# A change to a kernel

A Trainium2 kernel in Tile. Each change is traced through the code before it is run; then its result is given, and at the end why.

## The inputs

From the reference program:

~~~python
D_MODEL = 1024
BATCH = 1
SEQ = 256
DEPTH = 2
GRID_W = 64
CTX_LEN = 256
N_MIXERS = 2
N_LRU_LAYERS = (DEPTH + N_MIXERS - 1) // N_MIXERS
N_ATTN_LAYERS = DEPTH // N_MIXERS
D_RNN = D_MODEL
N_LRU_BLOCKS = 8
LRU_BLOCK = D_RNN // N_LRU_BLOCKS
CONV_W = 4
LRU_C = 8.0
HEAD_DIM = 64
N_HEADS = D_MODEL // HEAD_DIM
N_KV_HEADS = 4
KV_GROUP = N_HEADS // N_KV_HEADS
ROPE_THETA = 10000.0
Q_BLOCK = 128
N_EXPERTS = 16
N_EXPERT_GROUPS = 4
EXPERTS_PER_GROUP = N_EXPERTS // N_EXPERT_GROUPS
TOP_K = 2
EXPERT_FF = 512
N_MOD = 6
EPS = 1e-6
kernel_name = "hybrid_rglru_gqa_grouped_moe_dit"
~~~

The reference program's inputs, by name, type and shape:

~~~text
x: float32 [1, 256, 1024]
c: float32 [1, 1024]
ctx: float32 [1, 256, 1024]
c_ctx: float32 [1024]
ada_w: float32 [2, 1024, 6144]
ada_b: float32 [2, 6144]
norm_mix_w: float32 [2, 1024]
norm_ffn_w: float32 [2, 1024]
lru_in_w: float32 [1, 1024, 2048]
lru_conv_w: float32 [1, 4, 1024]
lru_conv_b: float32 [1, 1024]
lru_gate_a_w: float32 [1, 2, 8, 128, 128]
lru_gate_a_b: float32 [1, 2, 1024]
lru_gate_x_w: float32 [1, 2, 8, 128, 128]
lru_gate_x_b: float32 [1, 2, 1024]
lru_lambda: float32 [1, 2, 1024]
lru_out_w: float32 [1, 1024, 1024]
attn_qkv_w: float32 [1, 1024, 1536]
attn_q_norm_w: float32 [1, 64]
attn_k_norm_w: float32 [1, 64]
attn_o_w: float32 [1, 1024, 1024]
router_w: float32 [1024, 16]
router_b: float32 [16]
moe_w1: float32 [2, 16, 1024, 512]
moe_w3: float32 [2, 16, 1024, 512]
moe_w2: float32 [2, 16, 512, 1024]
~~~

## The kernel

This version passes the check below. Parts that the changes do not touch are left out, as marked.

~~~python
from contextlib import ExitStack
import concourse.bass as bass
import concourse.tile as tile
from concourse import mybir
from concourse._compat import with_exitstack
F32 = mybir.dt.float32
BF16 = mybir.dt.bfloat16
I32 = mybir.dt.int32
AF = mybir.ActivationFunctionType
ALU = mybir.AluOpType
AX = mybir.AxisListType
ET = mybir.EngineType
D = 1024
NK = 8
E = 16
FF = 512
EPS = 1e-6
NW = 6
FAR = 8192
C_ID, C_LT, C_IO, C_D2, C_D4 = 0, 128, 256, 384, 512
C_COS, C_SIN = 640, 768
C_LM = 896
C_P = 912
C_J = 913
C_CG = 916
C_N = 980
@with_exitstack
def hybrid_kernel(ctx: ExitStack, tc: tile.TileContext, x, c, ctxt, c_ctx, ada_w, ada_b, norm_mix_w, norm_ffn_w,
                  lru_in_w, lru_conv_w, lru_conv_b, lru_gate_a_w, lru_gate_a_b, lru_gate_x_w, lru_gate_x_b,
                  lru_lambda, lru_out_w, attn_qkv_w, attn_q_norm_w, attn_k_norm_w, attn_o_w,
                  router_w, router_b, moe_w1, moe_w3, moe_w2, cf, out, dbg=None):
    nc = tc.nc
    PSUM = bass.MemoryType.PSUM
    cp = ctx.enter_context(tc.tile_pool(name="const", bufs=1))
    wp = ctx.enter_context(tc.tile_pool(name="weights", bufs=NW))
    ps = ctx.enter_context(tc.tile_pool(name="psum", bufs=8, space=PSUM))
    dp = ctx.enter_context(tc.tile_pool(name="dram", bufs=1, space=bass.MemoryType.DRAM))
    def bank(name="bank"):
        return ps.tile([128, 512], F32, tag="bank", name=name)
    def show(name, ap):
        if dbg is not None and name in dbg:
            nc.gpsimd.dma_start(dbg[name], ap)
    jobs = []
    live = {}
    state = {"sent": 0}
    def kview(w, n0, n1):
        return w[:, n0:n1].rearrange("(k p) f -> p k f", p=128)
    def add_job(key, parts):
        jobs.append((key, parts))
    def send():
        if state["sent"] >= len(jobs):
            return
        key, parts = jobs[state["sent"]]
        state["sent"] += 1
        t = wp.tile([128, 4096], F32, tag="w", name="w")
        for lo, hi, src in parts:
            dst = t[:, lo:hi]
            nd = len(src.shape)
            if nd == 3:
                dst = dst.rearrange("p (a b) -> p a b", a=src.shape[1])
            nc.sync.dma_start(dst, src)
        live[key] = t
    def take(key):
        return live[key]
    def done(key):
        live.pop(key)
        send()
    def ada_job(i, n):
        add_job(("ada", i, n), [(0, 4096, kview(ada_w[i], n * 512, n * 512 + 512))])
    for n in range(4):
        ada_job(0, n)
    iw = lru_in_w[0]
    for h in range(2):
# ... lines 74 to 79 left out
            ])
        for n in range(4):
            ada_job(0, 4 + 4 * h + n)
    for n in range(4):
        ada_job(1, n)
    for h in range(2):
        add_job(("out", h), [(0, 4096, lru_out_w[0][h * 512:(h + 1) * 512].rearrange("(k p) f -> p k f", p=128))])
    for n in range(4, 12):
        ada_job(1, n)
    def moe_jobs(i):
        for e in range(E):
            add_job(("w1", i, e), [(0, 4096, kview(moe_w1[i][e], 0, FF))])
            add_job(("w3", i, e), [(0, 4096, kview(moe_w3[i][e], 0, FF))])
            add_job(("w2", i, e), [(0, 4096, moe_w2[i][e].rearrange("(k p) f -> p k f", p=128))])
    moe_jobs(0)
    for n in (2, 0, 1):
        add_job(("qkv", n), [(0, 4096, kview(attn_qkv_w[0], n * 512, n * 512 + 512))])
    for h in range(2):
        add_job(("o", h), [(0, 4096, attn_o_w[0][h * 512:(h + 1) * 512].rearrange("(k p) f -> p k f", p=128))])
    moe_jobs(1)
    cst = cp.tile([128, C_N], F32, name="cst")
    nc.scalar.dma_start(cst, cf)
    ident = cst[:, C_ID:C_ID + 128]
    crow = cp.tile([16, 128], F32, name="crow")
    nc.scalar.dma_start(crow[0:8, :], c_ctx.rearrange("(k p) -> k p", p=128))
    nc.scalar.dma_start(crow[8:16, :], c[0].rearrange("(k p) -> k p", p=128))
    xr = cp.tile([128, 4, D], F32, name="xr")
    nc.scalar.dma_start(xr[:, 0:2, :], ctxt[0].rearrange("(a p) d -> p a d", p=128))
    nc.scalar.dma_start(xr[:, 2:4, :], x[0].rearrange("(a p) d -> p a d", p=128))
    for _ in range(NW):
        send()
    v1 = cp.tile([128, 128], F32, name="v1")
    v2 = cp.tile([128, 128], F32, name="v2")
    nc.gpsimd.memset(v2, 0.0)
    def rows(t, at, src):
        n = src.shape[0]
        nc.scalar.dma_start(t[at:at + n, :], src)
# ... lines 117 to 124 left out
    rw = cp.tile([128, NK, E], F32, name="rw")
    nc.scalar.dma_start(rw, router_w.rearrange("(k p) e -> p k e", p=128))
    rb = cp.tile([128, E], F32, name="rb")
    nc.scalar.dma_start(rb, router_b.unsqueeze(0).to_broadcast([128, E]))
    qkw = cp.tile([128, 2, 64], F32, name="qkw")
    nc.scalar.dma_start(qkw[:, 0, :], attn_q_norm_w.to_broadcast([128, 64]))
    nc.scalar.dma_start(qkw[:, 1, :], attn_k_norm_w.to_broadcast([128, 64]))
    eps = cp.tile([128, 1], F32, name="eps")
    nc.vector.memset(eps, EPS)
    pt = bank()
    nc.tensor.transpose(pt[:, 0:16], crow, ident[0:16, 0:16])
    st = cp.tile([128, NK, 32], F32, name="st")
# ... lines 137 to 142 left out
    vt = cp.tile([128, 256], F32, name="vt")
# ... lines 144 to 147 left out
    lt_b = cp.tile([128, 128], BF16, name="lt_b")
    nc.vector.tensor_copy(lt_b, cst[:, C_LT:C_LT + 128])
    io_b = cp.tile([128, 128], BF16, name="io_b")
    nc.vector.tensor_copy(io_b, cst[:, C_IO:C_IO + 128])
    dup_b = cp.tile([128, 256], BF16, name="dup_b")
    nc.vector.tensor_copy(dup_b, cst[:, C_D2:C_D2 + 256])
    ones_b = cp.tile([128, 128], BF16, name="ones_b")
    nc.vector.memset(ones_b, 1.0)
    adT = [cp.tile([128, 48, 2], F32, name=f"adT{i}") for i in range(2)]
    adx = ctx.enter_context(tc.tile_pool(name="adx", bufs=2))
    def ada(i, n):
        w = take(("ada", i, n)).rearrange("p (k f) -> p k f", k=NK)
        pa = bank()
        for r in range(2):
            for g in range(4):
                nc.tensor.matmul(pa[32 * g:32 * g + 32, :], st[:, 4 * r + g, :], w[:, 4 * r + g, :],
                                 start=r == 0, stop=r == 1, skip_group_check=True, tile_position=(0, 32 * g))
        done(("ada", i, n))
        ra = adx.tile([128, 512], F32, tag="ra", name="ra")
        nc.scalar.activation(ra, pa, AF.Copy)
        pb = bank()
        for q in range(4):
            nc.tensor.transpose(pb[:, q * 128:(q + 1) * 128], ra[:, q * 128:(q + 1) * 128], ident)
        rs = adx.tile([128, 4, 2], F32, tag="rs", name="rs")
        nc.vector.tensor_reduce(rs, pb.rearrange("p (q g j) -> p q j g", q=4, g=4)[:, :, 0:2, :], AX.X, ALU.add)
        nc.vector.tensor_add(adT[i][:, 4 * n:4 * n + 4, :], rs,
                             adab[:, i * 48 + 4 * n:i * 48 + 4 * n + 4].unsqueeze(2).to_broadcast([128, 4, 2]))
    SH_M, SC_M, G_M, SH_F, SC_F, G_F = range(6)
    def vec(i, m):
        return adT[i][:, m * 8:m * 8 + 8, :]
    def scale_vec(i, m, gain0, name):
        t = cp.tile([128, NK, 2], F32, name=name)
        g = vt[:, gain0 + i * 8:gain0 + i * 8 + 8].unsqueeze(2).to_broadcast([128, NK, 2])
        nc.vector.scalar_tensor_tensor(t, vec(i, m), 1.0, g, ALU.add, ALU.mult)
        return t
    def spread(dst, v, j):
        for h in range(2):
            pb = bank()
            for k in range(4):
                nc.tensor.matmul(pb[:, k * 128:(k + 1) * 128], v[:, 4 * h + k, j:j + 1].to_broadcast([128, 128]),
                                 ident, start=True, stop=True)
            nc.scalar.activation(dst[:, h * 512:(h + 1) * 512], pb, AF.Copy)
    def rstds(pool, srcs, junk):
        n = len(srcs)
        ss = pool.tile([128, 4], F32, tag="ss", name="ss")
        for a, s in enumerate(srcs):
            nc.scalar.activation(junk, s, AF.Square, accum_out=ss[:, a:a + 1])
        nc.scalar.activation(ss[:, 0:n], ss[:, 0:n], AF.Sqrt, bias=eps, scale=1.0 / D)
        rr = pool.tile([128, 4], F32, tag="rr", name="rr")
        nc.vector.reciprocal(rr[:, 0:n], ss[:, 0:n])
        return rr
    def mixer_in(pool, i, hT):
        junk = pool.tile([128, D], F32, tag="junk", name="junk", bufs=1)
        rr = rstds(pool, [xr[:, a, :] for a in range(4)], junk)
        A = scale_vec(i, SC_M, 96, f"am{i}")
        B = vec(i, SH_M)
        for j in range(2):
            xn = pool.tile([128, 2, D], F32, tag="xn", name="xn")
            for a in range(2):
                nc.vector.tensor_scalar(xn[:, a, :], xr[:, 2 * j + a, :], rr[:, 2 * j + a:2 * j + a + 1], None, ALU.mult)
            for k in range(NK):
                pb = bank()
                for a in range(2):
                    nc.tensor.transpose(pb[:, a * 128:(a + 1) * 128], xn[:, a, k * 128:(k + 1) * 128], ident)
                dst = hT[:, k, j * 256:(j + 1) * 256]
                if k % 2:
                    nc.scalar.activation(dst, pb[:, 0:256], AF.Identity, bias=B[:, k, j:j + 1], scale=A[:, k, j:j + 1])
                else:
                    nc.vector.tensor_scalar(dst, pb[:, 0:256], A[:, k, j:j + 1], B[:, k, j:j + 1], ALU.mult, ALU.add)
    def residual(pool, i, m, chunk, pbs, gb):
        for h in range(2):
            sl = slice(h * 512, h * 512 + 512)
            t = pool.tile([128, 512], F32, tag="rt", name="rt")
            nc.vector.tensor_mul(t, pbs[h], gb[chunk // 2][:, sl])
            nc.vector.tensor_add(xr[:, chunk, sl], xr[:, chunk, sl], t)
    for n in range(4):
        ada(0, n)
    k8 = cp.tile([128, 16], F32, name="k8")
    k8n = cp.tile([128, 16], F32, name="k8n")
    k4 = cp.tile([128, 16], F32, name="k4")
    sw = cp.tile([128, 4, 16], F32, name="sw")
    def lambda_terms():
        nl, w, s, s2 = (sw[:, a, :] for a in range(4))
# ... lines 231 to 248 left out
    with tc.tile_pool(name="big0", bufs=1) as bp:
        hT = bp.tile([128, NK, 512], F32, name="hT")
        yT = bp.tile([128, NK, 512], F32, name="yT")
        with tc.tile_pool(name="n0", bufs=2) as n0:
            mixer_in(n0, 0, hT)
        show("hT0", hT)
        with tc.tile_pool(name="m0", bufs=1) as mp:
            upad = [mp.tile([128, 2, 260], F32, name=f"upad{a}") for a in range(2)]
            for a in range(2):
                nc.gpsimd.memset(upad[a], 0.0)
            def front(b):
                w = take(("in", b // 4)).rearrange("p (k f) -> p k f", k=NK)
                cs = slice((b % 4) * 128, (b % 4) * 128 + 128)
                pu = bank()
                for k in range(NK):
                    nc.tensor.matmul(pu, w[:, k, cs], hT[:, k, :], start=k == 0, stop=k == NK - 1)
                if b % 4 == 3:
                    done(("in", b // 4))
                up = upad[b % 2]
                nc.scalar.activation(up[:, :, 2:258], pu.rearrange("p (s t) -> p s t", s=2), AF.Copy)
                uc = mp.tile([128, 512], F32, tag="uc", name="uc", bufs=2)
                ucv = uc.rearrange("p (s t) -> p s t", s=2)
                nc.vector.tensor_scalar(ucv, up[:, :, 0:256], convw[:, b:b + 1], convb[:, b:b + 1], ALU.mult, ALU.add)
                for k in range(1, 4):
                    nc.vector.scalar_tensor_tensor(ucv, up[:, :, k:k + 256], convw[:, k * 8 + b:k * 8 + b + 1], ucv,
                                                   ALU.mult, ALU.add)
                return uc
            def gate_mm(b, uc):
                g = take("gates").rearrange("p (m d n e) -> p m d n e", m=2, d=2, n=8)
                r = {}
                for m in range(2):
                    for d in range(2):
                        pg = bank()
                        nc.tensor.matmul(pg, g[:, m, d, b, :], uc, start=True, stop=True)
                        t = mp.tile([128, 512], F32, tag=f"g{m}{d}", name=f"g{m}{d}")
                        bias = (gab, gxb)[m][:, d * 8 + b:d * 8 + b + 1]
                        nc.scalar.activation(t, pg, AF.Sigmoid, bias=bias)
                        r[m, d] = t
                if b == 7:
                    done("gates")
                return r
            def back(b, uc, r, pg):
                e = {}
                for d in range(2):
                    col = d * 8 + b
                    e[d] = mp.tile([128, 512], F32, tag=f"e{d}", name=f"e{d}")
                    nc.scalar.activation(e[d], r[0, d], AF.Exp, scale=k8n[:, col:col + 1])
                    nc.scalar.activation(r[0, d], r[0, d], AF.Tanh, scale=k4[:, col:col + 1])
                gl = mp.tile([128, 512], F32, tag="gl", name="gl")
                nc.scalar.activation(gl, pg, AF.Gelu_apprx_tanh)
                for d in range(2):
                    nc.scalar.activation(r[0, d], r[0, d], AF.Sqrt)
                hs = {}
                for d in range(2):
                    nc.vector.tensor_mul(r[1, d], r[1, d], uc)
                    nc.vector.scalar_tensor_tensor(r[0, d], e[d], 1.0, r[0, d], ALU.add, ALU.mult)
                    nc.vector.tensor_mul(r[1, d], r[1, d], r[0, d])
                    h = mp.tile([128, 512], F32, tag=f"h{d}", name=f"h{d}")
                    if d == 0:
                        nc.vector.tensor_tensor_scan(h, e[d], r[1, d], 0.0, ALU.mult, ALU.add)
                    else:
                        nc.vector.tensor_tensor_scan(h[:, 255::-1], e[d][:, 255::-1], r[1, d][:, 255::-1], 0.0,
                                                     ALU.mult, ALU.add)
                        nc.vector.tensor_tensor_scan(h[:, 511:255:-1], e[d][:, 511:255:-1], r[1, d][:, 511:255:-1],
                                                     h[:, 0:1], ALU.mult, ALU.add)
                    hs[d] = h
                nc.vector.tensor_add(hs[0], hs[0], hs[1])
                nc.vector.tensor_mul(yT[:, b, :], hs[0], gl)
            def gelu_mm(b):
                w = take(("ing", b // 4)).rearrange("p (k f) -> p k f", k=NK)
                cs = slice((b % 4) * 128, (b % 4) * 128 + 128)
                pg = bank()
                for k in range(NK):
                    nc.tensor.matmul(pg, w[:, k, cs], hT[:, k, :], start=k == 0, stop=k == NK - 1)
                if b % 4 == 3:
                    done(("ing", b // 4))
                return pg
            uc = front(0)
            for b in range(8):
                pg = gelu_mm(b)
                r = gate_mm(b, uc)
                nxt = front(b + 1) if b < 7 else None
                back(b, uc, r, pg)
                uc = nxt
                if b == 3:
                    for n in range(4, 8):
                        ada(0, n)
            for n in range(8, 12):
                ada(0, n)
        show("yT0", yT)
        with tc.tile_pool(name="o0", bufs=2) as op:
            gb = [op.tile([128, D], F32, name=f"gm{j}", bufs=1) for j in range(2)]
            for j in range(2):
                spread(gb[j], vec(0, G_M), j)
            for n in range(4):
                ada(1, n)
            for a in range(4):
                pbs = [bank(), bank()]
                for k in range(NK):
                    w = take(("out", k // 4)).rearrange("p (k f) -> p k f", k=4)
                    for h in range(2):
                        nc.tensor.matmul(pbs[h], yT[:, k, a * 128:(a + 1) * 128], w[:, k % 4, h * 512:(h + 1) * 512],
                                         start=k == 0, stop=k == NK - 1)
                residual(op, 0, G_M, a, pbs, gb)
            done(("out", 0))
            done(("out", 1))
    show("xr0", xr)
    def moe(i, chunks, filler):
        C = len(chunks)
        T = 128 * C
        conds = sorted({a // 2 for a in chunks})
        hr = dp.tile([T, D], F32, name=f"hr{i}")
        yr = dp.tile([2 * T, D], F32, name=f"yr{i}")
        rp = ctx2.enter_context(tc.tile_pool(name=f"route{i}", bufs=1))
        A = scale_vec(i, SC_F, 112, f"af{i}")
        lg = rp.tile([128, C, E], F32, name="lg")
        with tc.tile_pool(name=f"r{i}", bufs=2) as q:
            ab, bb = {}, {}
            for j in conds:
                ab[j] = q.tile([128, D], F32, name=f"ab{j}", bufs=1)
                bb[j] = q.tile([128, D], F32, name=f"bb{j}", bufs=1)
                spread(ab[j], A, j)
                spread(bb[j], vec(i, SH_F), j)
            junk = q.tile([128, D], F32, tag="junk", name="junk", bufs=1)
            rr = rstds(q, [xr[:, a, :] for a in chunks], junk)
            for n, a in enumerate(chunks):
                j = a // 2
                h = q.tile([128, D], F32, tag="h", name="h")
                nc.vector.scalar_tensor_tensor(h, xr[:, a, :], rr[:, n:n + 1], ab[j], ALU.mult, ALU.mult)
                nc.vector.tensor_add(h, h, bb[j])
                nc.scalar.dma_start(hr[n * 128:(n + 1) * 128, :], h)
                hT = q.tile([128, D], F32, tag="hT", name="hT")
# ... lines 381 to 394 left out
            def small(shape, name, dt=F32):
                return q.tile(shape, dt, name=name, bufs=1)
# ... lines 397 to 428 left out
            gk = ranks(gs, C, "k2")
            nc.vector.tensor_scalar(gk, gk, 0.5, None, ALU.is_lt)
            nc.vector.tensor_mul(m.rearrange("p (n i) -> p n i", i=4), m.rearrange("p (n i) -> p n i", i=4),
                                 gk.unsqueeze(2).to_broadcast([128, G4, 4]))
            mb = small([128, C * E], "mb", BF16)
            nc.vector.tensor_copy(mb, m)
            pp = bank()
            for n in range(C):
                nc.tensor.matmul(pp[:, n * E:(n + 1) * E], lt_b, mb[:, n * E:(n + 1) * E], start=True, stop=n == 0)
                for n2 in range(n):
                    nc.tensor.matmul(pp[:, n * E:(n + 1) * E], ones_b, mb[:, n2 * E:(n2 + 1) * E], start=False,
                                     stop=n2 == n - 1)
            pcn = bank()
            for n in range(C):
                nc.tensor.matmul(pcn[:, 0:E], ones_b, mb[:, n * E:(n + 1) * E], start=n == 0, stop=n == C - 1)
            cn = rp.tile([128, E], I32, name="cn")
            nc.vector.tensor_copy(cn, pcn[:, 0:E])
            show(f"cn{i}", cn)
            ps1 = rp.tile([128, C * E], F32, name="ps1")
            nc.vector.scalar_tensor_tensor(ps1, pp[:, 0:C * E], 1.0, m, ALU.add, ALU.mult)
            nc.vector.tensor_mul(pm, pf, m)
            nc.vector.tensor_reduce(mx, pm.rearrange("p (c e) -> p c e", c=C), AX.X, ALU.add)
            nc.vector.reciprocal(mx, mx)
            gate = small([128, C, E], "gate")
            nc.vector.tensor_mul(gate, pm.rearrange("p (c e) -> p c e", c=C), mx.unsqueeze(2).to_broadcast([128, C, E]))
            V = rp.tile([128, C, E, 6], BF16, name="V")
            cg = cst[:, C_CG:C_CG + C * E].rearrange("p (c e) -> p c e", c=C)
            nc.vector.tensor_copy(V[:, :, :, 0], cst[:, C_P:C_P + 1].unsqueeze(2).to_broadcast([128, C, E]))
            nc.vector.tensor_copy(V[:, :, :, 1], cg)
            nc.vector.scalar_tensor_tensor(V[:, :, :, 2], rk.rearrange("p (c e) -> p c e", c=C), float(C), cg,
                                           ALU.mult, ALU.add)
            for s in range(3):
                nc.vector.tensor_copy(V[:, :, :, 3 + s], gate)
                if s < 2:
                    nc.vector.tensor_sub(gate, gate, V[:, :, :, 3 + s])
        ps1v = ps1.rearrange("p (c e) -> p c e", c=C)
        wk = ctx2.enter_context(tc.tile_pool(name=f"moe{i}", bufs=2))
        def lists(e0, ne, b, pool, tag):
            pr = bank()
            for e in range(e0, e0 + ne):
                for n in range(C):
                    oh = wk.tile([128, 128], BF16, tag="oh", name="oh", bufs=4)
                    if b == 0:
                        nc.vector.tensor_scalar(oh, io_b, ps1v[:, n, e:e + 1], None, ALU.is_equal)
                    else:
                        nc.vector.tensor_scalar(oh, io_b, 128.0 * b, ps1v[:, n, e:e + 1], ALU.add, ALU.is_equal)
                    nc.tensor.matmul(pr[:, (e - e0) * 6:(e - e0) * 6 + 6], oh, V[:, n, e, :], start=n == 0, stop=n == C - 1)
            w = ne * 6
            r1 = wk.tile([128, w], BF16, tag=f"r1{tag}", name="r1")
            nc.vector.tensor_copy(r1, pr[:, 0:w])
            p2 = bank()
            for v in range(2):
                nc.tensor.matmul(p2[:, v * w:(v + 1) * w], dup_b[:, v * 128:(v + 1) * 128], r1, start=True, stop=True)
            r = wk.tile([128, 3, ne, 6], F32, tag=f"r{tag}", name="r")
            nc.vector.tensor_copy(r[:, 0].rearrange("p e c -> p (e c)"), r1)
            nc.vector.tensor_copy(r[:, 1:3].rearrange("p v e c -> p (v e c)"), p2[:, 0:2 * w])
            gi = pool.tile([128, ne], I32, tag=f"gi{tag}", name="gi")
            f = wk.tile([128, 3, ne], F32, tag=f"f{tag}", name="f")
            nc.vector.scalar_tensor_tensor(f[:, 0], r[:, 0, :, 1], 128.0, r[:, 0, :, 0], ALU.mult, ALU.add)
            nc.vector.tensor_scalar(gi, f[:, 0], float(FAR), None, ALU.add)
            yi = pool.tile([128, 3, ne], I32, tag=f"yi{tag}", name="yi")
            nc.vector.scalar_tensor_tensor(f, r[:, :, :, 2], 128.0, r[:, :, :, 0], ALU.mult, ALU.add)
            for v in range(3):
                nc.vector.tensor_scalar(yi[:, v], f[:, v], float(1 << v), cst[:, C_J + v:C_J + v + 1], ALU.mult, ALU.add)
            gt = pool.tile([128, 3, ne], F32, tag=f"gt{tag}", name="gt")
            nc.vector.tensor_add(gt, r[:, :, :, 5], r[:, :, :, 4])
            nc.vector.tensor_add(gt, gt, r[:, :, :, 3])
            return gi, yi, gt
        NX = 3
        xg = [wk.tile([128, D], F32, name=f"xg{a}", bufs=1) for a in range(NX + 1)]
        for a in range(NX + 1):
            nc.gpsimd.memset(xg[a], 0.0)
        def gather(dst, idx):
            nc.gpsimd.indirect_dma_start(out=dst, out_offset=None, in_=hr[:, :],
                                         in_offset=bass.IndirectOffsetOnAxis(ap=idx, axis=0),
                                         bounds_check=T - 1, oob_is_err=False)
        def turn(src, tag):
            hT = wk.tile([128, NK, 128], F32, tag=tag, name="hTe")
            for s in range(2):
                pb = bank()
                for k in range(4):
                    kk = 4 * s + k
                    nc.tensor.transpose(pb[:, k * 128:(k + 1) * 128], src[:, kk * 128:(kk + 1) * 128], ident)
                dst = hT[:, 4 * s:4 * s + 4, :].rearrange("p k t -> p (k t)")
                if s == 0:
                    nc.vector.tensor_copy(dst, pb)
                else:
                    nc.scalar.activation(dst, pb, AF.Copy)
            return hT
        def block(v, hT, W1, W3, W2, gt, yi):
            G = 1 << v
            Tn = 128 // G
            fg = FF // G
            nq = 4 // G
            p1, p3 = bank(), bank()
            for pw, W in ((p1, W1), (p3, W3)):
                for k in range(NK):
                    for g in range(G):
                        nc.tensor.matmul(pw[g * Tn:(g + 1) * Tn, 0:fg], hT[:, k, 0:Tn], W[:, k, g * fg:(g + 1) * fg],
                                         start=k == 0, stop=k == NK - 1, skip_group_check=True)
            s = wk.tile([128, FF], F32, tag="s", name="s")
            nc.scalar.activation(s[:, 0:fg], p1[:, 0:fg], AF.Silu)
            nc.vector.tensor_mul(s[:, 0:fg], s[:, 0:fg], p3[:, 0:fg])
            pa = bank()
            for q in range(nq):
                nc.tensor.transpose(pa[:, q * 128:(q + 1) * 128], s[:, q * 128:(q + 1) * 128], ident)
            aT = wk.tile([128, 512], F32, tag="aT", name="aT")
            nc.vector.tensor_copy(aT[:, 0:fg], pa[:, 0:fg])
            y = wk.tile([128, D], F32, tag="y", name="y")
            dg = D // G
            for h in range(2 if G == 1 else 1):
                py = bank()
                wd = min(dg, 512)
                for f in range(4):
                    g, q = divmod(f, nq)
                    for j in range(G):
                        nc.tensor.matmul(py[j * Tn:(j + 1) * Tn, 0:wd], aT[:, q * 128 + g * Tn:q * 128 + (g + 1) * Tn],
                                         W2[:, f, j * dg + h * 512:j * dg + h * 512 + wd],
                                         start=f == 0, stop=f == 3, skip_group_check=True)
                nc.scalar.activation(y[:, h * 512:h * 512 + wd], py[:, 0:wd], AF.Copy, scale=gt)
            nc.gpsimd.indirect_dma_start(out=yr[:, :].rearrange("r (g f) -> (r g) f", g=G),
                                         out_offset=bass.IndirectOffsetOnAxis(ap=yi, axis=0),
                                         in_=y[:, 0:dg], in_offset=None, bounds_check=2 * T * G - 1, oob_is_err=False)
        def pick(n, base, vs, hT, Ws, gt, yi, e):
            if len(vs) == 1:
                block(vs[0], hT, *Ws, gt[:, vs[0], e:e + 1], yi[:, vs[0], e:e + 1])
                return
            v = vs[0]
            with tc.If(n > base + (64 >> v)) as cmp:
                block(v, hT, *Ws, gt[:, v, e:e + 1], yi[:, v, e:e + 1])
            with cmp.Else():
                pick(n, base, vs[1:], hT, Ws, gt, yi, e)
        NG = 4
        info = {}
        for g in range(1):
            info[g] = lists(g * NG, NG, 0, rp, f"g{g}")
        for e in range(2):
            gather(xg[e % NX], info[e // NG][0][:, e % NG:e % NG + 1])
        hTs = {0: turn(xg[0], "hTe")}
        engines = [ET.PE, ET.Activation, ET.DVE, ET.Pool]
        for e in range(E):
            gi, yi, gt = info[e // NG]
            el = e % NG
            if e + 2 < E:
                if (e + 2) // NG not in info:
                    info[(e + 2) // NG] = lists((e + 2) // NG * NG, NG, 0, rp, f"g{(e + 2) // NG}")
                gather(xg[(e + 2) % NX], info[(e + 2) // NG][0][:, (e + 2) % NG:(e + 2) % NG + 1])
            if e + 1 < E:
                hTs[e + 1] = turn(xg[(e + 1) % NX], "hTe")
            Ws = [take((w, i, e)).rearrange("p (k f) -> p k f", k=n) for w, n in (("w1", 8), ("w3", 8), ("w2", 4))]
            n = nc.values_load(cn[0:1, e:e + 1], engines=engines, min_val=0, max_val=T)
            with tc.If(n > 0):
                pick(n, 0, [0, 1, 2], hTs.pop(e), Ws, gt, yi, el)
                def more(b):
                    with tc.If(n > 128 * b):
                        gi2, yi2, gt2 = lists(e, 1, b, wk, "x")
                        gather(xg[NX], gi2[:, 0:1])
                        hT2 = turn(xg[NX], "hTx")
                        pick(n, 128 * b, [0, 1, 2] if b == 1 else [0], hT2, Ws, gt2, yi2, 0)
                        if b + 1 < C:
                            more(b + 1)
                more(1)
            for w in ("w1", "w3", "w2"):
                done((w, i, e))
        with tc.tile_pool(name=f"fin{i}", bufs=2) as q:
            gf = {}
            for j in conds:
                gf[j] = q.tile([128, D], F32, name=f"gf{j}", bufs=1)
                spread(gf[j], vec(i, G_F), j)
            for n, a in enumerate(chunks):
                yy = q.tile([128, 2, D], F32, tag="yy", name="yy")
# ... lines 600 to 604 left out
                if i == 1:
                    nc.sync.dma_start(out[0, n * 128:(n + 1) * 128, :], xr[:, a, :])
    with ExitStack() as ctx2:
        moe(0, [0, 1, 2, 3], lambda: [ada(1, n) for n in range(4, 12)])
    show("xr1", xr)
    with tc.tile_pool(name="big1", bufs=1) as bp:
        kT = bp.tile([128, 4, 512], F32, name="kT")
        vv = bp.tile([128, 4, 256], F32, name="vv")
        qT = bp.tile([128, 8, 256], F32, name="qT")
        oT = bp.tile([128, 8, 256], F32, name="oT")
        with tc.tile_pool(name="a1", bufs=2) as ap:
            hT = ap.tile([128, NK, 512], F32, name="hT1", bufs=1)
            with tc.tile_pool(name="n1", bufs=1) as n1:
                mixer_in(n1, 1, hT)
            rope = ap.tile([128, 2, 2, 2, 64], F32, name="rope", bufs=1)
            for m in range(2):
                for n in range(2):
                    cos = cst[:, C_COS + n * 64:C_COS + n * 64 + 64]
# ... lines 623 to 628 left out
            def project(key, chunk_list):
                w = take(key).rearrange("p (k f) -> p k f", k=NK)
                res = []
                for a in chunk_list:
                    pb = bank()
                    for k in range(NK):
                        nc.tensor.matmul(pb, hT[:, k, a * 128:(a + 1) * 128], w[:, k, :], start=k == 0, stop=k == NK - 1)
                    res.append(pb)
                done(key)
                return res
            def head_rstd(pbs, nh):
                n = len(pbs)
                ss = ap.tile([128, n, nh], F32, tag=f"hs{nh}", name="hss", bufs=1)
                for a, pb in enumerate(pbs):
                    sq = ap.tile([128, 512], F32, tag="sq", name="sq")
                    nc.scalar.activation(sq[:, 0:nh * 64], pb[:, 0:nh * 64], AF.Square)
                    nc.vector.tensor_reduce(ss[:, a, :], sq[:, 0:nh * 64].rearrange("p (h f) -> p h f", f=64), AX.X, ALU.add)
                nc.scalar.activation(ss, ss, AF.Sqrt, bias=eps, scale=1.0 / 64)
                nc.vector.reciprocal(ss, ss)
                return ss
            def rotate(dst, qn, m, n, nh):
                co = rope[:, m, n, 0, :].unsqueeze(1).to_broadcast([128, nh, 64])
                nc.vector.tensor_mul(dst, qn, co)
                dv = qn.rearrange("p h (a t f) -> p h a t f", a=2, t=2)
                sv = rope[:, m, n, 1, :].rearrange("p (a t f) -> p a t f", a=2, t=2)
                tmp = ap.tile([128, 512], F32, tag="rtmp", name="rtmp")
                tv = tmp[:, 0:nh * 64].rearrange("p (h a t f) -> p h a t f", a=2, t=2, f=16)
                for t in range(2):
                    for a2 in range(2):
                        nc.vector.tensor_mul(tv[:, :, a2, t, :], dv[:, :, a2, 1 - t, :],
                                             sv[:, a2, t, :].unsqueeze(1).to_broadcast([128, nh, 16]))
                nc.vector.tensor_add(dst, dst, tmp[:, 0:nh * 64].rearrange("p (h f) -> p h f", f=64))
            kvs = project(("qkv", 2), range(4))
            rs = head_rstd(kvs, 4)
            for a in range(4):
                nc.scalar.activation(vv[:, a, :], kvs[a][:, 256:512], AF.Copy)
                kn = ap.tile([128, 4, 64], F32, tag="kn", name="kn")
                nc.vector.tensor_mul(kn, kvs[a][:, 0:256].rearrange("p (h f) -> p h f", f=64),
                                     rs[:, a, :].unsqueeze(2).to_broadcast([128, 4, 64]))
                kd = ap.tile([128, 4, 2, 64], F32, tag="kd", name="kd")
                if a < 2:
                    nc.vector.tensor_mul(kd[:, :, 0, :], kn, qkw[:, 1, :].unsqueeze(1).to_broadcast([128, 4, 64]))
                else:
                    rotate(kd[:, :, 0, :], kn, 1, a - 2, 4)
                nc.vector.tensor_copy(kd[:, :, 1, :], kd[:, :, 0, :])
                pb = bank()
                for h in range(4):
                    nc.tensor.transpose(pb[:, h * 128:(h + 1) * 128], kd[:, h, :, :].rearrange("p b f -> p (b f)"), ident)
                nc.scalar.activation(kT[:, :, a * 128:(a + 1) * 128], pb.rearrange("p (h t) -> p h t", h=4), AF.Copy)
            show("kT", kT)
            for half in range(2):
                qs = project(("qkv", half), (2, 3))
                rs = head_rstd(qs, 8)
                for n in range(2):
                    qn = ap.tile([128, 8, 64], F32, tag="qn", name="qn")
                    nc.vector.tensor_mul(qn, qs[n].rearrange("p (h f) -> p h f", f=64),
                                         rs[:, n, :].unsqueeze(2).to_broadcast([128, 8, 64]))
                    qq = ap.tile([128, 8, 64], F32, tag="qq", name="qq")
                    rotate(qq, qn, 0, n, 8)
                    pb = bank()
                    for h in range(4):
                        nc.tensor.transpose(pb[:, h * 128:(h + 1) * 128],
                                            qq[:, 2 * h:2 * h + 2, :].rearrange("p b f -> p (b f)"), ident)
                    nc.scalar.activation(qT[:, half * 4:half * 4 + 4, n * 128:(n + 1) * 128],
                                         pb.rearrange("p (h t) -> p h t", h=4), AF.Copy)
            show("qT", qT)
        with tc.tile_pool(name="a2", bufs=2) as ap:
            for pr in range(8):
                kv = pr // 2
                pT = {}
                for u in range(2):
                    lo = 64 * u
                    pt_ = ap.tile([128, 4, 256], F32, tag=f"pT{u}", name="pT")
                    for n in range(2):
                        sb = bank()
                        nc.tensor.matmul(sb, qT[lo:lo + 64, pr, n * 128:(n + 1) * 128], kT[lo:lo + 64, kv, :],
                                         start=True, stop=True)
                        mx = ap.tile([128, 2], F32, tag="mx", name="mx")
                        nc.vector.tensor_reduce(mx[:, 0:1], sb, AX.X, ALU.max)
                        nc.vector.tensor_scalar(mx[:, 0:1], mx[:, 0:1], -0.125, None, ALU.mult)
                        pe = ap.tile([128, 512], F32, tag="pe", name="pe")
                        nc.scalar.activation(pe, sb, AF.Exp, bias=mx[:, 0:1], scale=0.125, accum_out=mx[:, 1:2])
                        nc.vector.reciprocal(mx[:, 1:2], mx[:, 1:2])
                        nc.vector.tensor_scalar(pe, pe, mx[:, 1:2], None, ALU.mult)
                        tb = bank()
                        for s in range(4):
                            nc.tensor.transpose(tb[:, s * 128:(s + 1) * 128], pe[:, s * 128:(s + 1) * 128], ident)
                        nc.vector.tensor_copy(pt_[:, :, n * 128:(n + 1) * 128], tb.rearrange("p (s t) -> p s t", s=4))
                    pT[u] = pt_
                ob = bank()
                for s in range(4):
                    for u in range(2):
                        nc.tensor.matmul(ob[64 * u:64 * u + 64, 0:256], vv[:, s, kv * 64:kv * 64 + 64], pT[u][:, s, :],
                                         start=s == 0, stop=s == 3, skip_group_check=True)
                nc.scalar.activation(oT[:, pr, :], ob[:, 0:256], AF.Copy)
            show("oT", oT)
            gb = [None, ap.tile([128, D], F32, name="gm_1", bufs=1)]
            spread(gb[1], vec(1, G_M), 1)
            for n in range(2):
                pbs = [bank(), bank()]
                for k in range(NK):
                    w = take(("o", k // 4)).rearrange("p (k f) -> p k f", k=4)
                    for h in range(2):
                        nc.tensor.matmul(pbs[h], oT[:, k, n * 128:(n + 1) * 128], w[:, k % 4, h * 512:(h + 1) * 512],
                                         start=k == 0, stop=k == NK - 1)
                residual(ap, 1, G_M, 2 + n, pbs, gb)
            done(("o", 0))
            done(("o", 1))
    show("xr2", xr)
    with ExitStack() as ctx2:
        moe(1, [2, 3], lambda: None)
def _constants():
    import numpy as np
    a = np.zeros((128, C_N), np.float32)
    i = np.arange(128)
    a[:, C_ID:C_ID + 128] = np.eye(128)
    a[:, C_LT:C_LT + 128] = i[:, None] < i[None, :]
    a[:, C_IO:C_IO + 128] = i + 1
    a[:, C_D2:C_D2 + 128] = i[:, None] == i[None, :] % 64
    a[:, C_D4:C_D4 + 128] = i[:, None] == i[None, :] % 32
    half = np.float32(16)
    inv = np.float32(10000.0) ** (-np.arange(16, dtype=np.float32) / half)
    t = np.arange(256)
    for ax, pos in enumerate((t // 64, t % 64)):
        ang = pos.astype(np.float32)[:, None] * inv
        for n in range(2):
            co, si = np.cos(ang[n * 128:n * 128 + 128]), np.sin(ang[n * 128:n * 128 + 128])
            at = C_COS + n * 64 + ax * 32
            a[:, at:at + 16] = co
            a[:, at + 16:at + 32] = co
            at = C_SIN + n * 64 + ax * 32
            a[:, at:at + 16] = -si
            a[:, at + 16:at + 32] = si
    e = np.arange(4)
    a[:, C_LM:C_LM + 16] = (e[None, :] < e[:, None]).reshape(-1)
    a[:, C_P] = i
    for v in range(3):
        a[:, C_J + v] = FAR * (1 << v) + i // (128 >> v)
    a[:, C_CG:C_CG + 64] = np.repeat(np.arange(4) - FAR // 128, 16)
    return a
_INS = ['x', 'c', 'ctx', 'c_ctx', 'ada_w', 'ada_b', 'norm_mix_w', 'norm_ffn_w', 'lru_in_w', 'lru_conv_w', 'lru_conv_b',
        'lru_gate_a_w', 'lru_gate_a_b', 'lru_gate_x_w', 'lru_gate_x_b', 'lru_lambda', 'lru_out_w', 'attn_qkv_w',
        'attn_q_norm_w', 'attn_k_norm_w', 'attn_o_w', 'router_w', 'router_b', 'moe_w1', 'moe_w3', 'moe_w2']
_OUTS = [((1, 256, 1024), 'float32')]
def kernel(**inputs):
# ... lines 774 to 780 left out
    for name in _INS + ['consts']:
        a = _constants() if name == 'consts' else _np.ascontiguousarray(inputs[name])
        arrays[f"in_{name}_dram"] = a
        args.append(nc.dram_tensor(f"in_{name}_dram", a.shape, _mybir.dt.from_np(a.dtype), kind="ExternalInput").ap())
    for i, (shape, dtype) in enumerate(_OUTS):
        dt = _mybir.dt.from_np(_np.dtype(dtype))
        args.append(nc.dram_tensor(f"out_{i}_dram", shape, dt, kind="ExternalOutput").ap())
# ... lines 788 to 793 left out
~~~

## The check

Each version is built for the chip and then run in the instruction-level simulator with its race detector on. The run must end, and the outputs must be finite and agree with the reference within bounds. A version can fail by a data race, a semaphore race, a deadlock, NaN or inf, wrong values, a read of memory that it has not written, or a refusal by the build. The simulator fills memory that was never written with NaN and refuses most reads of bytes that still belong to an earlier tile. Tile gives a tile its slot at its first write; tiles of one tag take their slots in the order in which the code first writes them, while other ready work may be reordered; a deadlock over slots is found when the kernel is built.

## Change 1, to the kernel above

~~~diff
--- before.py
+++ after.py
@@ -15,7 +15,7 @@
 E = 16
 FF = 512
 EPS = 1e-6
-NW = 6
+NW = 7
 FAR = 8192
 C_ID, C_LT, C_IO, C_D2, C_D4 = 0, 128, 256, 384, 512
 C_COS, C_SIN = 640, 768
@@ -80,11 +80,9 @@
             ])
         for n in range(4):
             ada_job(0, 4 + 4 * h + n)
-    for n in range(4):
-        ada_job(1, n)
     for h in range(2):
         add_job(("out", h), [(0, 4096, lru_out_w[0][h * 512:(h + 1) * 512].rearrange("(k p) f -> p k f", p=128))])
-    for n in range(4, 12):
+    for n in range(4):
         ada_job(1, n)
     def moe_jobs(i):
         for e in range(E):
@@ -92,10 +90,14 @@
             add_job(("w3", i, e), [(0, 4096, kview(moe_w3[i][e], 0, FF))])
             add_job(("w2", i, e), [(0, 4096, moe_w2[i][e].rearrange("(k p) f -> p k f", p=128))])
     moe_jobs(0)
+    for n in range(4, 10):
+        ada_job(1, n)
     for n in (2, 0, 1):
         add_job(("qkv", n), [(0, 4096, kview(attn_qkv_w[0], n * 512, n * 512 + 512))])
     for h in range(2):
         add_job(("o", h), [(0, 4096, attn_o_w[0][h * 512:(h + 1) * 512].rearrange("(k p) f -> p k f", p=128))])
+    for n in range(10, 12):
+        ada_job(1, n)
     moe_jobs(1)
     cst = cp.tile([128, C_N], F32, name="cst")
     nc.scalar.dma_start(cst, cf)
@@ -328,20 +330,17 @@
                 pg = gelu_mm(b)
                 r = gate_mm(b, uc)
                 nxt = front(b + 1) if b < 7 else None
+                if b < 6:
+                    ada(0, 4 + b)
                 back(b, uc, r, pg)
                 uc = nxt
-                if b == 3:
-                    for n in range(4, 8):
-                        ada(0, n)
-            for n in range(8, 12):
+            for n in range(10, 12):
                 ada(0, n)
         show("yT0", yT)
         with tc.tile_pool(name="o0", bufs=2) as op:
             gb = [op.tile([128, D], F32, name=f"gm{j}", bufs=1) for j in range(2)]
             for j in range(2):
                 spread(gb[j], vec(0, G_M), j)
-            for n in range(4):
-                ada(1, n)
             for a in range(4):
                 pbs = [bank(), bank()]
                 for k in range(NK):
@@ -462,7 +461,8 @@
                 if s < 2:
                     nc.vector.tensor_sub(gate, gate, V[:, :, :, 3 + s])
         ps1v = ps1.rearrange("p (c e) -> p c e", c=C)
-        wk = ctx2.enter_context(tc.tile_pool(name=f"moe{i}", bufs=2))
+        work = ExitStack()
+        wk = work.enter_context(tc.tile_pool(name=f"moe{i}", bufs=2))
         def lists(e0, ne, b, pool, tag):
             pr = bank()
             for e in range(e0, e0 + ne):
@@ -515,20 +515,23 @@
                 else:
                     nc.scalar.activation(dst, pb, AF.Copy)
             return hT
-        def block(v, hT, W1, W3, W2, gt, yi):
+        def up(v, hT, W1, W3, s):
             G = 1 << v
             Tn = 128 // G
             fg = FF // G
-            nq = 4 // G
             p1, p3 = bank(), bank()
             for pw, W in ((p1, W1), (p3, W3)):
                 for k in range(NK):
                     for g in range(G):
                         nc.tensor.matmul(pw[g * Tn:(g + 1) * Tn, 0:fg], hT[:, k, 0:Tn], W[:, k, g * fg:(g + 1) * fg],
                                          start=k == 0, stop=k == NK - 1, skip_group_check=True)
-            s = wk.tile([128, FF], F32, tag="s", name="s")
             nc.scalar.activation(s[:, 0:fg], p1[:, 0:fg], AF.Silu)
             nc.vector.tensor_mul(s[:, 0:fg], s[:, 0:fg], p3[:, 0:fg])
+        def down(v, s, W2, gt, yi):
+            G = 1 << v
+            Tn = 128 // G
+            fg = FF // G
+            nq = 4 // G
             pa = bank()
             for q in range(nq):
                 nc.tensor.transpose(pa[:, q * 128:(q + 1) * 128], s[:, q * 128:(q + 1) * 128], ident)
@@ -549,15 +552,14 @@
             nc.gpsimd.indirect_dma_start(out=yr[:, :].rearrange("r (g f) -> (r g) f", g=G),
                                          out_offset=bass.IndirectOffsetOnAxis(ap=yi, axis=0),
                                          in_=y[:, 0:dg], in_offset=None, bounds_check=2 * T * G - 1, oob_is_err=False)
-        def pick(n, base, vs, hT, Ws, gt, yi, e):
+        def pick(n, base, vs, fn):
             if len(vs) == 1:
-                block(vs[0], hT, *Ws, gt[:, vs[0], e:e + 1], yi[:, vs[0], e:e + 1])
+                fn(vs[0])
                 return
-            v = vs[0]
-            with tc.If(n > base + (64 >> v)) as cmp:
-                block(v, hT, *Ws, gt[:, v, e:e + 1], yi[:, v, e:e + 1])
+            with tc.If(n > base + (64 >> vs[0])) as cmp:
+                fn(vs[0])
             with cmp.Else():
-                pick(n, base, vs[1:], hT, Ws, gt, yi, e)
+                pick(n, base, vs[1:], fn)
         NG = 4
         info = {}
         for g in range(1):
@@ -573,23 +575,32 @@
                 if (e + 2) // NG not in info:
                     info[(e + 2) // NG] = lists((e + 2) // NG * NG, NG, 0, rp, f"g{(e + 2) // NG}")
                 gather(xg[(e + 2) % NX], info[(e + 2) // NG][0][:, (e + 2) % NG:(e + 2) % NG + 1])
+            W1, W3, W2 = [take((w, i, e)).rearrange("p (k f) -> p k f", k=n) for w, n in (("w1", 8), ("w3", 8), ("w2", 4))]
+            n = nc.values_load(cn[0:1, e:e + 1], engines=engines, min_val=0, max_val=T)
+            hT = hTs.pop(e)
+            s = wk.tile([128, FF], F32, tag="s", name="s")
+            with tc.If(n > 0):
+                pick(n, 0, [0, 1, 2], lambda v: up(v, hT, W1, W3, s))
             if e + 1 < E:
                 hTs[e + 1] = turn(xg[(e + 1) % NX], "hTe")
-            Ws = [take((w, i, e)).rearrange("p (k f) -> p k f", k=n) for w, n in (("w1", 8), ("w3", 8), ("w2", 4))]
-            n = nc.values_load(cn[0:1, e:e + 1], engines=engines, min_val=0, max_val=T)
             with tc.If(n > 0):
-                pick(n, 0, [0, 1, 2], hTs.pop(e), Ws, gt, yi, el)
+                pick(n, 0, [0, 1, 2], lambda v: down(v, s, W2, gt[:, v, el:el + 1], yi[:, v, el:el + 1]))
                 def more(b):
                     with tc.If(n > 128 * b):
                         gi2, yi2, gt2 = lists(e, 1, b, wk, "x")
                         gather(xg[NX], gi2[:, 0:1])
                         hT2 = turn(xg[NX], "hTx")
-                        pick(n, 128 * b, [0, 1, 2] if b == 1 else [0], hT2, Ws, gt2, yi2, 0)
+                        def both(v):
+                            s2 = wk.tile([128, FF], F32, tag="s", name="s")
+                            up(v, hT2, W1, W3, s2)
+                            down(v, s2, W2, gt2[:, v, 0:1], yi2[:, v, 0:1])
+                        pick(n, 128 * b, [0, 1, 2] if b == 1 else [0], both)
                         if b + 1 < C:
                             more(b + 1)
                 more(1)
             for w in ("w1", "w3", "w2"):
                 done((w, i, e))
+        work.close()
         with tc.tile_pool(name=f"fin{i}", bufs=2) as q:
             gf = {}
             for j in conds:
@@ -605,17 +616,20 @@
                 if i == 1:
                     nc.sync.dma_start(out[0, n * 128:(n + 1) * 128, :], xr[:, a, :])
     with ExitStack() as ctx2:
-        moe(0, [0, 1, 2, 3], lambda: [ada(1, n) for n in range(4, 12)])
+        moe(0, [0, 1, 2, 3], lambda: [ada(1, n) for n in range(4)])
+    for n in range(4, 10):
+        ada(1, n)
     show("xr1", xr)
     with tc.tile_pool(name="big1", bufs=1) as bp:
         kT = bp.tile([128, 4, 512], F32, name="kT")
         vv = bp.tile([128, 4, 256], F32, name="vv")
         qT = bp.tile([128, 8, 256], F32, name="qT")
-        oT = bp.tile([128, 8, 256], F32, name="oT")
-        with tc.tile_pool(name="a1", bufs=2) as ap:
-            hT = ap.tile([128, NK, 512], F32, name="hT1", bufs=1)
-            with tc.tile_pool(name="n1", bufs=1) as n1:
+        with ExitStack() as actx:
+            hp = actx.enter_context(tc.tile_pool(name="h1", bufs=1))
+            hT = hp.tile([128, NK, 512], F32, name="hT1")
+            with tc.tile_pool(name="n1", bufs=2) as n1:
                 mixer_in(n1, 1, hT)
+            ap = actx.enter_context(tc.tile_pool(name="a1", bufs=2))
             rope = ap.tile([128, 2, 2, 2, 64], F32, name="rope", bufs=1)
             for m in range(2):
                 for n in range(2):
@@ -693,34 +707,49 @@
                                          pb.rearrange("p (h t) -> p h t", h=4), AF.Copy)
             show("qT", qT)
         with tc.tile_pool(name="a2", bufs=2) as ap:
-            for pr in range(8):
+            oT = ap.tile([128, 8, 256], F32, name="oT", bufs=1)
+            pT, pes = {}, {}
+            def score(pr, u, n):
+                lo = 64 * u
+                sb = bank()
+                nc.tensor.matmul(sb, qT[lo:lo + 64, pr, n * 128:(n + 1) * 128], kT[lo:lo + 64, pr // 2, :],
+                                 start=True, stop=True)
+                mx = ap.tile([128, 2], F32, tag="mx", name="mx", bufs=4)
+                nc.vector.tensor_reduce(mx[:, 0:1], sb, AX.X, ALU.max)
+                nc.vector.tensor_scalar(mx[:, 0:1], mx[:, 0:1], -0.125, None, ALU.mult)
+                pe = ap.tile([128, 512], F32, tag="pe", name="pe", bufs=4)
+                nc.scalar.activation(pe, sb, AF.Exp, bias=mx[:, 0:1], scale=0.125, accum_out=mx[:, 1:2])
+                nc.vector.reciprocal(mx[:, 1:2], mx[:, 1:2])
+                nc.vector.tensor_scalar(pe, pe, mx[:, 1:2], None, ALU.mult)
+                pes[pr, u, n] = pe
+            def flip(pr, u, n):
+                if n == 0:
+                    pT[pr, u] = ap.tile([128, 4, 256], F32, tag=f"pT{u}", name="pT")
+                pe = pes.pop((pr, u, n))
+                tb = bank()
+                for s in range(4):
+                    nc.tensor.transpose(tb[:, s * 128:(s + 1) * 128], pe[:, s * 128:(s + 1) * 128], ident)
+                dst = pT[pr, u][:, :, n * 128:(n + 1) * 128]
+                if n == 0:
+                    nc.vector.tensor_copy(dst, tb.rearrange("p (s t) -> p s t", s=4))
+                else:
+                    nc.scalar.activation(dst, tb.rearrange("p (s t) -> p s t", s=4), AF.Copy)
+            def weigh(pr):
                 kv = pr // 2
-                pT = {}
-                for u in range(2):
-                    lo = 64 * u
-                    pt_ = ap.tile([128, 4, 256], F32, tag=f"pT{u}", name="pT")
-                    for n in range(2):
-                        sb = bank()
-                        nc.tensor.matmul(sb, qT[lo:lo + 64, pr, n * 128:(n + 1) * 128], kT[lo:lo + 64, kv, :],
-                                         start=True, stop=True)
-                        mx = ap.tile([128, 2], F32, tag="mx", name="mx")
-                        nc.vector.tensor_reduce(mx[:, 0:1], sb, AX.X, ALU.max)
-                        nc.vector.tensor_scalar(mx[:, 0:1], mx[:, 0:1], -0.125, None, ALU.mult)
-                        pe = ap.tile([128, 512], F32, tag="pe", name="pe")
-                        nc.scalar.activation(pe, sb, AF.Exp, bias=mx[:, 0:1], scale=0.125, accum_out=mx[:, 1:2])
-                        nc.vector.reciprocal(mx[:, 1:2], mx[:, 1:2])
-                        nc.vector.tensor_scalar(pe, pe, mx[:, 1:2], None, ALU.mult)
-                        tb = bank()
-                        for s in range(4):
-                            nc.tensor.transpose(tb[:, s * 128:(s + 1) * 128], pe[:, s * 128:(s + 1) * 128], ident)
-                        nc.vector.tensor_copy(pt_[:, :, n * 128:(n + 1) * 128], tb.rearrange("p (s t) -> p s t", s=4))
-                    pT[u] = pt_
                 ob = bank()
                 for s in range(4):
                     for u in range(2):
-                        nc.tensor.matmul(ob[64 * u:64 * u + 64, 0:256], vv[:, s, kv * 64:kv * 64 + 64], pT[u][:, s, :],
+                        nc.tensor.matmul(ob[64 * u:64 * u + 64, 0:256], vv[:, s, kv * 64:kv * 64 + 64], pT[pr, u][:, s, :],
                                          start=s == 0, stop=s == 3, skip_group_check=True)
                 nc.scalar.activation(oT[:, pr, :], ob[:, 0:256], AF.Copy)
+            combos = [(pr, u, n) for pr in range(8) for u in range(2) for n in range(2)]
+            for t in range(len(combos) + 5):
+                if t < len(combos):
+                    score(*combos[t])
+                if 0 <= t - 3 < len(combos):
+                    flip(*combos[t - 3])
+                if t >= 8 and (t - 4) % 4 == 0:
+                    weigh((t - 8) // 4)
             show("oT", oT)
             gb = [None, ap.tile([128, D], F32, name="gm_1", bufs=1)]
             spread(gb[1], vec(1, G_M), 1)
@@ -736,7 +765,7 @@
             done(("o", 1))
     show("xr2", xr)
     with ExitStack() as ctx2:
-        moe(1, [2, 3], lambda: None)
+        moe(1, [2, 3], lambda: [ada(1, n) for n in range(10, 12)])
 def _constants():
     import numpy as np
     a = np.zeros((128, C_N), np.float32)
~~~

### Trace

1. Hunks in order.
   - `NW = 7`: tag "w" gets a seventh 16 KiB slot.
   - Jobs: `ada(1,0..3)` go after "out", `4..9` after `moe_jobs(0)`, `10..11` after "o".
   - LRU loop: `ada(0,4+b)` runs for b<6, and 10, 11 run after the loop. `ada(1,0..3)` leaves "o0".
   - MoE: `wk` moves into `work`, closed before "fin". `block` splits into `up` and `down`, with `s` allocated outside the `If`. `pick` takes a function. `turn(e+1)` sits between two `If`s.
   - Between the layers: `ada(1,4..9)`, and both filler lambdas change.
   - Attention: pools "h1" and "a1" sit under `actx`, `n1` gets two buffers, and `oT` moves to "a2".
   - Scores become `score`/`flip`/`weigh`, with tags pe and mx at 4 buffers and pT keyed by (pr, u).

2. Does every `take(key)` find its key in `live`? Each `done` sends one job, so sent = 7 + dones. Lines 74 to 79 are left out. The keys taken are in0, in1, ing0, ing1 and gates, and the exact order inside them is unseen.
   - Assume in0, ing0, gates at indices 4 to 6. Then ada0 4..7 are 7 to 10, in1 and ing1 are 11 and 12, ada0 8..11 are 13 to 16, out is 17 and 18, ada1 0..3 are 19 to 22, and moe0 is 23 to 70.
   - After the first four `ada`, indices 0 to 10 are sent.
   - b=0: `ada(0,4)` sends 11. b=1: sends 12. b=2: `front(3)` does done(in0), sending 13, then `ada(0,6)` sends 14.
   - b=3: done(ing0) sends 15. `front(4)` takes in1, which is live. `ada(0,7)` sends 16.
   - b=4 takes ing1, live, and `ada(0,8)` (13) is live. b=5 takes 14.
   - b=6 and 7: done in1, ing1 and gates send 19 to 21. ada 10 and 11 send 22 and 23.
   - Live is then out0, out1, ada1 0..3 and w1-0, which is seven.

3. Later queue.
   - After "out", 24 and 25 are sent. The moe(0) filler takes 19 to 22, all live, and sends 26 to 29.
   - The expert loop then has triple e, triple e+1 and w1 of e+2, for e up to 13.
   - After moe(0), 71 jobs are done and 71 to 77 are live: ada1 4..9 and qkv2. The six `ada` calls send 78 to 83: qkv0, qkv1, o0, o1, ada 10, ada 11.
   - The qkv and o dones send 84 to 88. The filler of moe(1) takes 82 and 83, live, leaving two triples and w1-2.

   Every key is present, and no `send` precedes the `done` that frees its slot.

4. Is `filler` called? No printed line calls it, and the call must lie in the omitted routing lines. In the passing code the eight ada1 jobs stand ahead of moe0 in the FIFO, so `take(("w1",0,0))` could not succeed without it. The call therefore precedes the expert loop. Whether it also runs for i=1 is unseen; the `lambda: None` passed there fits an unconditional call.

5. Are modulation columns written before they are read? `ada(i,n)` writes columns 4n to 4n+3.
   - `mixer_in(1)` reads 0 to 15: n=0..3, done in moe(0). `spread(gb[1], vec(1, G_M), 1)` reads 16 to 23: n=4,5.
   - moe(1) reads SH_F 24 to 31 and SC_F 32 to 39 at its top: n=6..9, done before attention. G_F 40 to 47 is read in "fin", after the filler's n=10,11.
   - Layer 0: G_M (n=4,5) is read in "o0", after b=1. All twelve are done by then.

6. Space, in bytes per partition. Weights 7·16384 = 114688. The printed `cp` tiles come to about 27760, and adx to 4160. Base is 146608, against about 208 KiB = 212992.
   - m0: 32768 + 26688 = 59456, total 206064.
   - n1: 20480 + 16384 + about 20600, smaller.
   - a1: 20480 + 16384 + (rope 2048, sq 4096, rtmp 4096, kn 2048, kd 4096, qn 4096, qq 4096, sums 128 = 24704) = 61568, total 208176.
   - a2: 20480 + pT 16384 + pe 8192 + oT 8192 + gm_1 4096 + rt 4096 + mx 128 = 61568, total 208176.
   - moe: about 53760 for wk and 2048 for rp, total near 202400. "fin" no longer stacks on wk.

   The tightest margin is about 4,700 bytes. The omitted tiles, of unseen size, would have to exceed that. The old nesting of n1 inside a1 summed to about 212300 on the same count, so unseen tiles are probably small.

7. Does the attention schedule run ahead of its slots?
   - t=0: score(0,0,0). t=3: score of combo 3, flip of combo 0; four pe are live, of four slots. t=4: score needs a slot, freed by the flip at t=3.
   - t=8: weigh(0), whose flips ran at t=3..6. Middle: t=20 gives weigh(3), combos 12..15 flipped at 15..18.
   - Last: t=36 gives weigh(7), with combos 28..31 flipped at 31..34; range(37) includes 36.
   - pT0 of pr=2 is first written at t=11, after weigh(0) at t=8, so two slots suffice.
   - `flip` makes pT at n=0, before n=1. The ACT copy reads PSUM and writes F32 SBUF, which is legal for that engine.
   - At most a few banks of eight are held. `oT` is written in full by weigh(0..7) before the output projection, inside "a2".

8. Can `s`, allocated outside the `If` but first written inside a branch, be read unwritten or raced?
   - `up` and `down` branch on the same `n`, with the same thresholds 64, 32. For v=1, `up` writes s[:, 0:256] on all 128 partitions and `down` transposes two 128-column pieces; v=2 uses 128 columns. If n=0, neither runs.
   - Could a later branch miss the slot wait because the first static write is in another branch? The previous occupant is read by PE transposes. The new write is the Silu, which waits on p1's matmuls; the Trainium skill (TensorE page) says MATMULs complete in program order, so those transposes are finished. The DVE multiply follows the Silu on the same bytes.

   The order holds by data flow in every branch.

9. Could tag "s" deadlock? In `more`, `s2` takes a slot after `down` has read `s`. Even if `s(e)` is held to the end of that `If`, one slot remains, and each `s2` ends inside its own branch.

10. Is `turn(e+1)` between the `If`s safe? xg[(e+1)%3] was gathered in trip e-1 (or in the prologue). The gather of trip e goes to xg[(e+2)%3], last read by turn(e-1) in trip e-2. hTe holds e and e+1 in two slots; the occupant e-1 was last read in the previous trip's `If`.

11. Names and pool order. `work.close()` closes wk above rp, in LIFO order. n1 closes before a1 opens above h1, and `ap` is bound before its first call. Lambdas run at once, so late binding is harmless. Is wk memory reused by "fin" while a scatter still reads `y`? Tile's release of a tile depends on all its accessors, the indirect DMA included.

12. Weighing. The queue, modulation reads, slots and branch pairing all close. The riskiest new access is `s` crossing two `If`s, closed by `pick(n, 0, [0, 1, 2], lambda v: down(...))` branching on the same `n`, together with PE order. Residual doubt lies in the unseen filler call and the space margin. The forecast is a pass.

Verdict before the run: it passes the check (chance of passing: 83 in 100).

### Result

The version deadlocked.

~~~text
DeadlockException: Deadlock detected!
Tile s_1873 (needed by I-1822, BassTileConditionalBlock from kernel.py::589) is waiting for a slot of tag 's' (without tag= or offset=, a tile's tag is its name) of pool 'moe0' (bufs=2); only 1 of that tag's slots is held (by s_1610), but this control-flow block can't start until as many are free as its body uses.
If the tiles on a line above must be live at the same time, raise bufs= for their tag or give some of them another tag.
  line 817, in kernel: with _tile.TileContext(nc) as tc:
~~~

## Trying a fix

The message says that I-1822, the block at line 589, needs s_1873 while s_1610 holds one of the two slots of tag 's' in 'moe0'. Counting from the hunk header `+575`, line 589 is `with tc.If(n > 128 * b):` in `more`. The change allocates `s` before the first `If` and reads it through `down` in the second, so it still holds its slot when `more` is reached inside that second `If`. The body of `more` allocates `s2` under tag "s" in its branches. One slot is free and the block is refused, so its demand is two; step 9 assumed one was enough. In the passing code no outer `s` was held there. One repair is to give the body two slots of its own. A separate tag for `s2` does so whatever the nesting; raising bufs= leaves both kinds in one count.

~~~diff
--- before.py
+++ after.py
@@ -592,5 +592,5 @@
                         hT2 = turn(xg[NX], "hTx")
                         def both(v):
-                            s2 = wk.tile([128, FF], F32, tag="s", name="s")
+                            s2 = wk.tile([128, FF], F32, tag="s2", name="s2")
                             up(v, hT2, W1, W3, s2)
                             down(v, s2, W2, gt2[:, v, 0:1], yi2[:, v, 0:1])
~~~

Tag "s2" is used only inside `more`, with two slots, the number that the passing code offered there. Tag "s" then carries one tile per trip, and two slots cover neighbouring trips. The new tag adds 2 x 2048 = 4096 bytes per partition to `wk`, raising the trace's total of near 202400 to about 206500, below the attention peak of 208176. Left are the unseen filler call, the unseen tiles and `s` crossing two conditional blocks; a pass is more likely than not. Chance of passing: 77 in 100.

The patched version passed the check.

The run confirms that a separate tag for `s2` ends the deadlock, and that two slots suffice for the body of `more`. The patch cures the fault for the check; it was not run on a chip. It keeps every part of the change and gives up 4096 bytes per partition. The message also offers more `bufs=` for tag "s", which no run tested. The unseen filler call and tiles proved no obstacle to the check.

## Why change 1 failed

The deciding rule comes from the message: this control-flow block can't start until as many slots of tag `s` are free as its body uses. How Tile counts the several `both` copies is not printed. A likely closing of the cycle is that the outer tile's slot returns only when the enclosing `If` is over, while the inner block must start first. Before the change, `block` created `s` inside the branch that used it, so no `s` was live across an `If` boundary.

On a chip. The build stops while the instructions are being ordered, so no program exists and nothing reaches a chip.

The trace in hindsight. Step 9 went wrong. It says "Even if `s(e)` is held to the end of that `If`, one slot remains, and each `s2` ends inside its own branch." It saw the held slot, but took one remaining slot as enough for the whole nested block. No line or page was cited for that.

The printed code gave the warning: `both` reuses `tag="s"` inside the `If` that reads the outer tile. `pick` with `[0, 1, 2]` repeats `both` in three branches, and `more(b + 1)` nests further ones. Tile schedules everything inside an `If` as one discrete unit, which should have prompted a count per block.

Step 8 followed data order through `s`, which does not bear on slot reservation. Step 12 then took `s` as the riskiest access but rested on branch pairing and PE order. Its statement that the slots "all close" repeats the error of step 9 and is false for tag `s`. The patched version passed with the queue, the attention schedule and the pool order untouched, so none of these carried a second fault that the check could see.

To carry over. When a tile is moved out of a conditional so that it lives across two `If` blocks, check whether any control-flow block that must start while the tile still holds its slot, such as one nested in the reading `If`, allocates the same tag. Where the block uses none of the tiles that hold slots of that tag, compare the slots its whole body uses with `bufs` minus those already held.
